# A change to a kernel

A Trainium2 kernel in raw Bass. Each change is traced through the code before it is run; then its result is given, and at the end why.

## The inputs

From the reference program:

~~~python
D_MODEL = 1024
BATCH = 1
SEQ = 256
DEPTH = 2
GRID_W = 64
CTX_LEN = 256
N_MIXERS = 2
N_RET_LAYERS = (DEPTH + 1) // 2
N_DIFF_LAYERS = DEPTH // 2
RET_HEADS = 4
RET_DK = D_MODEL // RET_HEADS
RET_DV = 2 * RET_DK
RET_CHUNK = 128
RET_IN = 2 * RET_HEADS * RET_DK + 3 * RET_HEADS * RET_DV
DIFF_HEADS = 8
DIFF_D = D_MODEL // (2 * DIFF_HEADS)
DIFF_Q_BLOCK = 128
FFN_HIDDEN = ((8 * D_MODEL // 3 + 127) // 128) * 128
CONV_W = 3
ROPE_BASE = 10000.0
EPS = 1e-6
DEPTH_2 = 1
HEAD_DIM = 64
N_HEADS_A = 8
N_HEADS_B = 8
D_A = N_HEADS_A * HEAD_DIM
D_B = N_HEADS_B * HEAD_DIM
N_IDX_HEADS = 8
IDX_DIM = 64
D_RNN = 512
N_RNN_BLOCKS = 8
RNN_BLOCK = D_RNN // N_RNN_BLOCKS
CONV_WIDTH = 4
LRU_C = 8.0
D_FF = 4 * D_MODEL
MOBA_BLOCK = 256
MOBA_TOPK = 3
DSA_MAX_TOPK = 256
Q_BLOCK = 128
N_BUCKETS = 32
MAX_DISTANCE = 128
N_BRANCHES = 3
N_ATTN_HEADS = N_HEADS_A + N_HEADS_B
NEG = -1e30
D_IN = sum(IN_SPLITS)
IN_OFFSETS = tuple(int(o) for o in np.cumsum(IN_SPLITS)[:-1])
def setup_inputs(seed=0):
    out = dict(first_inputs(seed))
    for name, value in second_inputs(seed + 1).items():
        if name != "x":
            out[name + "_2"] = value
    return out
def setup_inputs(seed=0):
    import zlib
    import numpy as np
    out = dict(_drawn_inputs(seed))
    spreads = {}
    factors = {'diff_lq1': 2.963,
     'diff_lk1': 4.29,
     'diff_lq2': 2.922,
     'diff_lk2': 3.953,
     'ffn_conv_b': 5.168,
     'b_r_2': 8.0,
     'b_i_2': 4.522}
    for name, (base, spread) in spreads.items():
        noise = np.random.default_rng([zlib.crc32(name.encode()), seed]).standard_normal(out[name].shape)
        drawn = base * np.exp(spread * noise) if base else spread * noise
        out[name] = __import__('jax').numpy.asarray(drawn.astype(out[name].dtype))
    for name, factor in factors.items():
        out[name] = (out[name] * factor).astype(out[name].dtype)
    return out
~~~

## The kernel

This version passes the check below. Parts that the changes do not touch are left out, as marked.

~~~python
import math
from contextlib import ExitStack
import numpy as np
import concourse.bass as bass
from concourse import mybir
ALU = mybir.AluOpType
ACT = mybir.ActivationFunctionType
AX = mybir.AxisListType
F32 = mybir.dt.float32
F32R = mybir.dt.float32r
BF16 = mybir.dt.bfloat16
P = 128
D = 1024
KD = D // P
SEQ, CTX = 256, 256
TOK = SEQ + CTX
EPS = 1e-6
NEG = -1e30
RH, RDK, RDV = 4, 256, 512
FH = 2816
FT = FH // P
DH, DD = 8, 64
# ... lines 23 to 28 left out
UNIT = 1024
SLOTS = 4
# ... lines 31 to 40 left out
    half = width // 2
# ... lines 42 to 50 left out
def shape_constants():
# ... lines 52 to 57 left out
    dc, ds = rope_tables(DD)
# ... lines 59 to 91 left out
class Track:
    def __init__(self, eng):
        self.eng, self.n, self.i, self.per, self.start, self.last = eng, {}, None, {}, {}, None
# ... lines 95 to 97 left out
    def mark(self, ins, sem):
        ins.then_inc(sem, 1)
        self.n[sem.name] = self.n.get(sem.name, 0) + 1
        self.last = sem
    def settle(self):
        self.eng.wait_ge(self.last, self.value(self.last))
    def enter(self, i, per):
        self.i, self.per, self.start = i, {s.name: c for s, c in per.items()}, dict(self.n)
    def leave(self, rounds):
        for name in set(self.n) | set(self.per):
            grown = self.n.get(name, 0) - self.start.get(name, 0)
            assert grown == self.per.get(name, 0), (name, grown, self.per.get(name, 0))
            self.n[name] = self.n.get(name, 0) + (rounds - 1) * grown
        self.i, self.per = None, {}
class Count:
    def __init__(self):
        self.base, self.i, self.per, self.start = 0, None, 0, 0
    def now(self):
        return self.base if self.i is None else self.base + self.i * self.per
    def next(self):
        v = self.now()
        self.base += 1
        return v
    def enter(self, i, per):
        self.i, self.per, self.start = i, per, self.base
    def leave(self, rounds):
        assert self.base - self.start == self.per, (self.base, self.start, self.per)
        self.base += (rounds - 1) * self.per
        self.i = None
def ds(i, n):
    return slice(i, i + n) if isinstance(i, int) else bass.ds(i, n)
def build(nc, a, out):
    ctx = ExitStack()
    with ctx:
        def sb(name, shape, dt=F32):
            return ctx.enter_context(nc.sbuf_tensor(name, shape, dt))
        def sem(name):
            return ctx.enter_context(nc.semaphore(name))
# ... lines 136 to 138 left out
        wh = sb("wh", [P, SLOTS, UNIT], F32R)
        wl = sb("wl", [P, SLOTS, UNIT], F32R)
        uh = sb("uh", [P, KD, TOK], F32R)
        ul = sb("ul", [P, KD, TOK], F32R)
# ... lines 143 to 146 left out
        junk = sb("junk", [P, D], BF16)
        ident = sb("ident", [P, P])
# ... lines 149 to 157 left out
        st = sb("st", [P, 72])
        lgt = sb("lgt", [P, 5, 12])
        lamt = sb("lamt", [P, 8])
        lamq = sb("lamq", [P, 4, DD])
        epsc = sb("epsc", [P, 1])
# ... lines 163 to 165 left out
        ps = ctx.enter_context(nc.psum_tensor("ps", [P, 8, 512], F32))
        def area(kb, *shape):
            n = int(np.prod(shape))
            o = int(kb * 256)
            assert o + n <= ARENA, (kb, shape)
            v = arena[:, o:o + n]
            if len(shape) == 1:
                return v
            names = "abcd"[:len(shape)]
            return v.rearrange(f"p ({' '.join(names)}) -> p {' '.join(names)}",
                               **dict(zip(names[1:], shape[1:])))
# ... lines 177 to 197 left out
        hid3 = area(0, MT, SEQ)
        lin = area(60, 2, 2, TOK)
        ah8, al8 = (v[:, :, :].rearrange("p j (k n) -> p (j k) n", k=2) for v in (ah, al))
        dqk = area(0, 4, 512)
# ... lines 202 to 208 stand in the diff
        dcos = kdif[:, 0:128].rearrange("p (a b) -> p a b", a=2)
        dsin = kdif[:, 128:256].rearrange("p (a b) -> p a b", a=2)
        qkt5 = area(0, 5, 4, SEQ)
# ... lines 212 to 249 left out
        raw_loaded = [sem(f"raw_loaded{j}") for j in range(SLOTS)]
        hi_done = sem("hi_done")
        lo_done = sem("lo_done")
        ak_hi, ak_lo = sem("ak_hi"), sem("ak_lo")
        unit_used = sem("unit_used")
        turned = sem("turned")
        act_evac = sem("act_evac")
        emptied = sem("emptied")
        act_own = sem("act_own")
        vec_own = sem("vec_own")
# ... lines 260 to 270 left out
        rows_done = sem("rows_done")
# ... lines 272 to 282 left out
        qk_rot = sem("qk_rot")
# ... lines 284 to 288 left out
        mix_loaded, causal_loaded = sem("mix_loaded"), sem("causal_loaded")
        out_stored = sem("out_stored")
        lam_loaded, lam_dots, lam_exp = sem("lam_loaded"), sem("lam_dots"), sem("lam_exp")
# ... lines 292 to 297 stand in the diff
        lru_sq, lru_root = sem("lru_sq"), sem("lru_root")
        yc_ready = sem("yc_ready")
        yc_hi, yc_lo = sem("yc_hi"), sem("yc_lo")
# ... lines 301 to 303 left out
        S_RETO = 4 + 8 * RH + 4
# ... lines 305 to 310 left out
        def _(sp):
            S = Count()
            def load(parts):
                s = S.next()
                for j in range(SLOTS):
                    if not (isinstance(s, int) and s == 0):
                        sp.wait_ge(lo_done, s * SLOTS + (j - SLOTS + 1))
# ... lines 318 to 410 left out
        def _(pe):
            S, G, A = Count(), Count(), Count()
            def open_group():
                half = 4 * (G.base % 2)
                g = G.next()
                if not (isinstance(g, int) and g < 2):
                    pe.wait_ge(emptied, g - 1)
                return half
            def three(o, lh, ll, rh, rl, first, last):
                pe.matmul(o, lh, rh, start=first, stop=False)
                pe.matmul(o, lh, rl, start=False, stop=False)
                return pe.matmul(o, ll, rh, start=False, stop=last)
            def units(fresh=False):
                s = S.next()
                for j in range(SLOTS):
                    pe.wait_ge(lo_done, s * SLOTS + (j + 1))
                    if fresh:
                        pe.wait_ge(u_low, SLOTS * (turned_norms[0] - 1) + (j + 1))
                    yield j
            def step_tokens(tiles, n=512, skip=lambda t: 0, fresh=False):
                hb = open_group()
                for j in units(fresh):
                    for k in range(2):
                        for t in tiles:
                            c = skip(t)
                            rh, rl = (w[:, j, k * n + c:(k + 1) * n] for w in (wh, wl))
                            f = 2 * j + k
                            mm = three(ps[:, hb + t, c:n], uh[:, f, t * P:(t + 1) * P], ul[:, f, t * P:(t + 1) * P],
                                       rh, rl, f == 0, f == KD - 1)
                    mm.then_inc(unit_used, 1)
            def step_features(n, fresh=False):
                hb = open_group()
                for j in units(fresh):
# ... lines 444 to 449 left out
                    mm.then_inc(unit_used, 1)
            def step_ada():
                hb = open_group()
                for j in units():
# ... lines 454 to 459 left out
                    mm.then_inc(unit_used, 1)
            def step_down(bank0, tiles, first, last, late=True, kt=None, half=False, src=None, finish=False):
# ... lines 462 to 465 left out
                for p, some in enumerate(passes):
                    for j in range(SLOTS):
                        if p == 0:
                            pe.wait_ge(lo_done, s * SLOTS + (j + 1))
                            if late:
                                pe.wait_ge(ak_lo, x * SLOTS + (j + 1))
# ... lines 472 to 480 left out
                        if p == len(passes) - 1:
                            mm.then_inc(unit_used, 1)
                        elif j == SLOTS - 1:
                            mm.then_inc(rows_done, 1)
            def turn_rows(batch, n, loads):
                pe.wait_ge(rows_loaded[batch % 2], 16 * loads)
                hb = open_group()
                pe.transpose(ps[:, hb, 0:n], rows[0:n, batch % 2, :], ident[0:n, 0:n]).then_inc(turned, 1)
            turned_norms = [0]
            def turn_normed(nt):
# ... lines 491 to 500 left out
                for part in range(2):
# ... lines 502 to 505 left out
                    for half in range(2):
# ... lines 507 to 511 left out
                        if part:
                            mm.then_inc(turned, 1)
# ... lines 514 to 516 left out
            def keep_clock(o, n):
                for _ in range(n):
                    pe.matmul(o, ident[:, :], ident[:, :], start=True, stop=True)
            def all_emptied():
                pe.wait_ge(emptied, G.now())
# ... lines 522 to 525 left out
            def turn_sums(c):
# ... lines 527 to 530 left out
                mm.then_inc(turned, 1)
# ... lines 532 to 539 left out
            pe.matmul(ps[0:16, hb, 0:384], tab, hot, start=True, stop=True).then_inc(turned, 1)
            turn_normed(4)
            def attend(v0, reads):
# ... lines 543 to 547 left out
                mm.then_inc(turned, 1)
            def turn_gated():
                for pairs in range(2):
# ... lines 551 to 555 left out
                    mm.then_inc(turned, 1)
            def head(h, before):
# ... lines 558 to 563 left out
                pe.wait_ge(qk_rot, h + 1)
# ... lines 565 to 568 left out
                mm.then_inc(turned, 1)
# ... lines 570 to 579 left out
                mm.then_inc(turned, 1)
# ... lines 581 to 583 left out
                pe.wait_ge(emptied, G.now() - 1)
# ... lines 585 to 597 left out
            pe.wait_ge(y_ready, RH)
            turn_gated()
            def project(nt, steps, late=True, src=None, half_last=False, kt=0):
                halves = [open_group() for _ in range(nt // 2)]
                bank0 = lambda t: halves[t // 2] + 2 * (t % 2)
                tiles = range(nt)
                k = lambda s: None if late else kt + 4 * s
                step_down(bank0, tiles, True, False, late, k(0), src=src)
                if steps > 2 and late:
                    with pe.Fori(0, steps - 2) as i:
                        S.enter(i, 1)
                        A.enter(i, 1)
                        step_down(bank0, tiles, False, False)
                    S.leave(steps - 2)
                    A.leave(steps - 2)
                step_down(bank0, tiles, False, True, late, k(steps - 1), half_last, src=src, finish=True)
            project(4, 4)
            turn_normed(4)
            with pe.Fori(0, 5) as i:
                S.enter(i, 2)
                G.enter(i, 2)
                step_features(TOK, fresh=True)
                step_features(TOK)
            S.leave(5)
            G.leave(5)
            step_features(TOK)
# ... lines 624 to 687 stand in the diff
                G.enter(i, 2)
                step_features(SEQ, fresh=True)
                step_features(SEQ)
            S.leave(5)
            G.leave(5)
            step_features(SEQ)
            project(2, 6, half_last=True)
# ... lines 695 to 709 left out
            mm.then_inc(turned, 1)
# ... lines 711 to 720 left out
            mm.then_inc(turned, 1)
# ... lines 722 to 724 left out
            for t, n in ((1, SEQ), (0, P)):
# ... lines 726 to 731 left out
                mm.then_inc(turned, 1)
                if t == 1:
                    step_tokens(range(2))
            def attend_scores(n):
                z, g = n // 2, n % 2
                hb = open_group()
                for t, bank, n in ((1, 0, SEQ), (0, 2, P)):
                    for x in range(4):
                        r, m = head_rows(4 * g + x)
                        i = x // 2
                        mm = pe.matmul(ps[:, hb + bank + x % 2, i * n:(i + 1) * n], qkt5[r, 2 * z, m, t * P:(t + 1) * P],
# ... lines 743 to 749 stand in the diff
                    o = (x % 2) * SEQ
                    pe.transpose(ps[:, hb + x // 2, o:o + P], e[:, 1024 + x * P:1024 + (x + 1) * P], ident[:, :])
                    pe.transpose(ps[:, hb + x // 2, o + P:o + SEQ], e[:, x * SEQ:x * SEQ + P], ident[:, :])
                    mm = pe.transpose(ps[:, hb + 2, x * P:(x + 1) * P], e[:, x * SEQ + P:(x + 1) * SEQ], ident[:, :])
                mm.then_inc(turned, 1)
            def attend_values(n, probabilities):
# ... lines 756 to 768 left out
                mm.then_inc(turned, 1)
# ... lines 770 to 777 left out
            values = G.now()
            pe.wait_ge(yc_lo, 1)
            for lh8, ll8, kt in ((ah8, al8, 0), (ah8, al8, 4), (uh[:, :, SEQ:TOK], ul[:, :, SEQ:TOK], 0)):
                if kt == 4:
                    pe.wait_ge(emptied, values)
# ... lines 783 to 790 left out
            mm.then_inc(turned, 1)
# ... lines 792 to 800 left out
            G.leave(4)
            project(2, 8)
        @block.scalar
        def _(act):
            T = Track(act)
            W, S, Q = Count(), Count(), Count()
# ... lines 807 to 817 stand in the diff
                    T.mark(act.activation(wh[:, j, 0:size], raw[:, j, 0:size], ACT.Copy), hi_done)
                    if late:
                        T.mark(act.activation(ah[:, j, 0:n], late(j), ACT.Copy), ak_hi)
            def step_full():
                half = 4 * (par.base % 2)
                par.next()
                T.settle()
                act.wait_ge(unit_used, S.next() * SLOTS + SLOTS)
                return half
            def group_full():
                half = 4 * (par.base % 2)
                par.next()
                T.settle()
                act.wait_ge(turned, Q.next() + 1)
                return half
# ... lines 833 to 835 left out
            def read_ada(row=1):
                hb = step_full()
                if not (isinstance(par.now(), int) and S.now() == 1):
                    act.wait_ge(ada_stored, 16 * ada.now())
# ... lines 840 to 842 left out
            def rms(tiles, src, width, cols, waits=None):
                for t in tiles:
                    if waits:
                        waits(t)
                    if T.last is not None:
                        T.settle()
                    T.mark(act.activation(junk[:, 0:width], src(t), ACT.Square, scale=float(width) ** -0.5,
                                          accum_out=st[:, cols[0] + t:cols[0] + t + 1]), act_own)
                T.settle()
                n = len(tiles)
                return act.activation(st[:, cols[1] + tiles[0]:cols[1] + tiles[0] + n],
                                      st[:, cols[0] + tiles[0]:cols[0] + tiles[0] + n], ACT.Sqrt, bias=epsc[:, 0:1])
# ... lines 855 to 919 left out
            def head(h, k, before):
# ... lines 921 to 930 left out
                for z in range(2):
                    T.mark(act.activation(dec[:, z, :], kdist[:, z, :], ACT.Exp,
                                          scale=lgt[:, 4, ds(h + 4 * z, 1)]), (act_own, decay_exp)[z])
# ... lines 934 to 968 left out
            def project(nt, steps, source, after, last_size=UNIT):
# ... lines 970 to 985 left out
            def rows_full(part):
                if part == 0:
                    projections[0] += 1
                    act.wait_ge(rows_done, projections[0])
                else:
                    act.wait_ge(unit_used, S.now() * SLOTS)
# ... lines 992 to 1006 left out
            def read_ffn(ft, n):
                p = par.base % 2
                hb = step_full()
                for m in range(2):
                    T.mark(act.activation(lin[:, p, m, 0:n], ps[:, hb + 2 + m, 0:n], ACT.Identity,
                                          scale=conv_col(n, ft + (FT + m)), bias=conv_col(n, ft + (3 * FT + m))),
                           (act_own, ffn_lin)[m])
                act.wait_ge(ffn_conv, F.next() + 1)
# ... lines 1015 to 1033 left out
            after = par.now()
            skip_group()
            project(4, 6, lambda k: hid[:, k, :], after, 512)
            shift0[0] = 0
# ... lines 1038 to 1088 stand in the diff
            prep(2)
            first = par.now()
            with act.Fori(0, 5) as i:
                for c, n in ((W, 2), (S, 2), (par, 2), (F, 2)):
                    c.enter(i, n)
                T.enter(i, {hi_done: 8, act_evac: 2, act_own: 2, ffn_lin: 2})
# ... lines 1095 to 1134 left out
            for m in range(4):
                T.mark(act.activation(xcv[:, m, :], ps[:, hb + m, 0:SEQ], ACT.Identity,
                                      scale=gcol[:, CW0 + 12 + m:CW0 + 13 + m], bias=gcol[:, CB0 + m:CB0 + m + 1]),
# ... lines 1138 to 1157 left out
            for t, n in ((1, SEQ), (0, P)):
                hb = group_full()
                if t == 0:
                    act.wait_ge(emptied, par.now() - 2)
                banks = 4 if n == SEQ else 2
                T.mark(act.activation(rl[:, 0:banks * 2, :], ps[:, hb:hb + banks, :].rearrange("p b (x n) -> p (b x) n", x=2),
                                      ACT.Relu), act_evac)
                if t == 1:
                    act.wait_ge(lru_arg, 1)
                    T.mark(act.activation(la, rt, ACT.Exp, scale=-1.0), act_own)
                    T.mark(act.activation(lt, rt, ACT.Tanh), lru_fun)
                    take_gate(1)
            indexed = par.now()
            act.wait_ge(lru_sq, 1)
# ... lines 1172 to 1178 stand in the diff
                    T.mark(act.activation(e[:, c0:c0 + w], e[:, c0:c0 + w], ACT.Exp, bias=st[:, c + x:c + 1 + x],
                                          accum_out=st[:, c + 8 + x:c + 9 + x]), exp_done if x == 7 else act_own)
            act.wait_ge(yc_ready, 1)
            T.mark(act.activation(uh[:, 0:4, SEQ:TOK], gy, ACT.Copy), yc_hi)
# ... lines 1183 to 1226 left out
            act.wait_ge(emptied, par.now())
# ... lines 1228 to 1242 left out
        def _(vec):
            T = Track(vec)
            W, S, Q, par, E = Count(), Count(), Count(), Count(), Count()
            norms = [0]
            def split(size=UNIT, late=None, n=0, units=range(SLOTS)):
                s = W.next() if units[-1] == SLOTS - 1 else W.now()
                x = A.next() if late else None
                for j in units:
                    vec.wait_ge(hi_done, s * SLOTS + (j + 1))
                    T.mark(vec.tensor_tensor(wl[:, j, 0:size], raw[:, j, 0:size], wh[:, j, 0:size], ALU.subtract), lo_done)
                    if late:
                        vec.wait_ge(ak_hi, x * SLOTS + (j + 1))
                        T.mark(vec.tensor_tensor(al[:, j, 0:n], late(j), ah[:, j, 0:n], ALU.subtract), ak_lo)
            def step_full():
                half = 4 * (par.base % 2)
                par.next()
                T.settle()
                vec.wait_ge(unit_used, S.next() * SLOTS + SLOTS)
                return half
            def group_full():
                half = 4 * (par.base % 2)
                par.next()
                T.settle()
                vec.wait_ge(turned, Q.next() + 1)
                return half
# ... lines 1268 to 1270 left out
            def act_read():
                vec.wait_ge(act_evac, E.next() + 1)
            def close():
                act_read()
                tick(emptied)
# ... lines 1276 to 1304 left out
            def prep(nt, gain0, scale0):
                for k in range(nt // 2):
                    if scale0 is None:
                        ins = vec.tensor_copy(acol[:, k, :], gcol[:, gain0:gain0 + 8])
                    else:
                        ins = vec.scalar_tensor_tensor(out=acol[:, k, :], in0=mcol[:, k, scale0:scale0 + 8], scalar=1.0,
# ... lines 1311 to 1335 left out
            def own(ins):
                T.mark(ins, vec_own)
                T.settle()
# ... lines 1339 to 1374 left out
            A = Count()
# ... lines 1376 to 1386 left out
            def head(h, k, before):
# ... lines 1388 to 1425 left out
                for z, blocks in enumerate((FWD_BLOCKS, BWD_BLOCKS)):
                    o = 0
                    for n, (kt, q0, w, d0) in enumerate(blocks):
                        last = z == 1 and n == len(blocks) - 1
# ... lines 1430 to 1471 left out
            def project(nt, steps, source, gate_dmas, last_size=UNIT):
# ... lines 1473 to 1515 left out
            def read_ffn(ft, n):
# ... lines 1517 to 1519 left out
                vec.wait_ge(ffn_lin, F.next() + 1)
# ... lines 1521 to 1554 left out
            for z in range(2):
                own(vec.tensor_tensor(lamq[:, z, :], lamq[:, z, :], lamq[:, 2 + z, :], ALU.mult))
                T.mark(vec.tensor_reduce(lamt[:, z:z + 1], lamq[:, z, :], AX.X, ALU.add), (vec_own, lam_dots)[z])
            vec.wait_ge(lam_exp, 1)
# ... lines 1559 to 1573 stand in the diff
                                                 s3[:, :, x, :].unsqueeze(1).to_broadcast([P, 8, 2, 16]), ALU.mult), vec_own)
                T.settle()
                T.mark(vec.tensor_tensor(dqk[:, 0:2, :], dqk[:, 0:2, :], drot, ALU.add), vec_own)
# ... lines 1577 to 1639 stand in the diff
            prep(2, 48, 32)
            with vec.Fori(0, 5) as i:
                for c, n in ((W, 2), (S, 2), (par, 2), (F, 2), (E, 2)):
                    c.enter(i, n)
                T.enter(i, {lo_done: 8, emptied: 2, vec_own: 6, ffn_conv: 2})
# ... lines 1645 to 1968 left out
~~~

## The check

Each version is built for the chip and then run in the instruction-level simulator with its race detector on. The run must end, and the outputs must be finite and agree with the reference within bounds. A version can fail by a data race, a semaphore race, a deadlock, NaN or inf, wrong values, a read of memory that it has not written, or a refusal by the build. The simulator fills memory that was never written with NaN and refuses most reads of bytes that still belong to an earlier tile.

## Change 1, to the kernel above

~~~diff
--- before.py
+++ after.py
@@ -202,7 +202,7 @@
         drot = area(8, 2, 512)
         dqt = area(12, 2, SEQ)
         dkt = area(14, 2, TOK)
-        dv = area(18, 4, 256)
+        dvs = [area(18, 4, 256), area(40, 4, 256)]
         dpr = area(22, 2, 4, TOK)
         dpt = area(60, 2, 4, SEQ)
         dy = area(38, 2, 2, P)
@@ -292,6 +292,12 @@
         exp_done = sem("exp_done")
         nmax_ready = sem("nmax_ready")
         prob_ready = sem("prob_ready")
+        dqk_turned, dqkt_ready = sem("dqk_turned"), sem("dqkt_ready")
+        dscored, dmax_ready = sem("dscored"), sem("dmax_ready")
+        dexp_done, dprob_ready = sem("dexp_done"), sem("dprob_ready")
+        dprob_turned, dpt_ready = sem("dprob_turned"), sem("dpt_ready")
+        dvalued, drms_done, dy_ready = sem("dvalued"), sem("drms_done"), sem("dy_ready")
+        dy_turned, dyt_hi, dyt_lo = sem("dy_turned"), sem("dyt_hi"), sem("dyt_lo")
         xc_lin = sem("xc_lin")
         lru_arg = sem("lru_arg")
         lru_fun = sem("lru_fun")
@@ -624,64 +630,148 @@
             turn_rows(5, 96, 13)
             project(4, 6, half_last=True)
             turn_normed(4)
-            def attend_pair(i, steps):
-                pe.wait_ge(qk_rot, i + (RH + 1))
-                hb = open_group()
+            heads_q = 4 * (G.base % 2)
+            side = 4 - heads_q
+            def turn_qk(i):
+                pe.wait_ge(qk_rot, RH + i + 1)
                 for h in range(2):
                     for t in range(2):
-                        pe.transpose(ps[:, hb, h * SEQ + t * P:h * SEQ + (t + 1) * P], dqk[:, t, h * P:(h + 1) * P], ident[:, :])
+                        pe.transpose(ps[:, heads_q, h * SEQ + t * P:h * SEQ + (t + 1) * P], dqk[:, t, h * P:(h + 1) * P], ident[:, :])
+                for h in range(2):
                     for t in range(4):
-                        mm = pe.transpose(ps[:, hb + 1 + h, t * P:(t + 1) * P],
+                        mm = pe.transpose(ps[:, heads_q + 1 + h, t * P:(t + 1) * P],
                                           dqk[:, t, 256 + h * P:256 + (h + 1) * P], ident[:, :])
-                mm.then_inc(turned, 1)
-                pe.wait_ge(emptied, G.now())
+                mm.then_inc(dqk_turned, 1)
+            def score(i, h, t):
+                if (h, t) == (0, 0):
+                    pe.wait_ge(dqkt_ready, i + 1)
+                    pe.wait_ge(emptied, values_group[0])
+                elif (h, t) != (1, 0):
+                    pe.wait_ge(dexp_done, 4 * i + h + t)
+                elif i:
+                    pe.wait_ge(dyt_lo, i)
+                b = side if (h, t) == (1, 0) else side + 2
+                for c in range(2):
+                    r = slice(64 * c, 64 * c + 64)
+                    mm = pe.matmul(ps[:, b + c, :], dqt[r, h, t * P:(t + 1) * P], dkt[r, h, :], start=True, stop=True)
+                mm.then_inc(dscored, 1)
+            def turn_dprob(i, h, b):
+                pe.wait_ge(dprob_ready, 4 * i + 2 * h + 2)
+                for k in range(4):
+                    for t in range(2):
+                        c = (k % 2) * SEQ + t * P
+                        mm = pe.transpose(ps[:, b + k // 2, c:c + P], dpr[:, h, t, k * P:(k + 1) * P], ident[:, :])
+                mm.then_inc(dprob_turned, 1)
+            def values(i):
+                pe.wait_ge(dpt_ready, 2 * i + 2)
+                pe.wait_ge(emptied, values_group[0])
                 for h in range(2):
-                    hb = open_group()
-                    for t in range(2):
-                        for c in range(2):
-                            r = slice(64 * c, 64 * c + 64)
-                            mm = pe.matmul(ps[:, hb + 2 * c + t, :], dqt[r, h, t * P:(t + 1) * P], dkt[r, h, :],
-                                           start=True, stop=True)
-                    mm.then_inc(turned, 1)
-                if steps:
-                    step_tokens(range(4), 512, lambda t: 0 if t < 2 else 256)
-                for h in range(2):
-                    pe.wait_ge(prob_ready, i * 2 + (h + 1))
-                    hb = open_group()
-                    for k in range(4):
-                        for t in range(2):
-                            c = (k % 2) * SEQ + t * P
-                            mm = pe.transpose(ps[:, hb + k // 2, c:c + P], dpr[:, h, t, k * P:(k + 1) * P], ident[:, :])
-                    mm.then_inc(turned, 1)
-                for h in range(2):
-                    pe.wait_ge(emptied, G.now() - 1)
-                    hb = open_group()
                     for t in range(2):
                         for k in range(4):
-                            mm = pe.matmul(ps[:, hb, t * P:(t + 1) * P], dpt[:, h, k, t * P:(t + 1) * P],
-                                           dv[:, k, h * P:(h + 1) * P], start=k == 0, stop=k == 3)
-                    mm.then_inc(turned, 1)
-                outputs = G.now()
-                if steps:
-                    step_tokens(range(4), 256)
-                pe.wait_ge(emptied, outputs)
-                hb = open_group()
+                            mm = pe.matmul(ps[:, side + h, t * P:(t + 1) * P], dpt[:, h, k, t * P:(t + 1) * P],
+                                           dvs[i % 2][:, k, h * P:(h + 1) * P], start=k == 0, stop=k == 3)
+                    mm.then_inc(dvalued, 1)
+            def turn_dy(i):
+                pe.wait_ge(dy_ready, 2 * i + 2)
                 for h in range(2):
                     for t in range(2):
-                        mm = pe.transpose(ps[:, hb, h * SEQ + t * P:h * SEQ + (t + 1) * P], dy[:, h, t, :], ident[:, :])
-                mm.then_inc(turned, 1)
-                keep_clock(ps[:, hb + 3, 0:P], 6)
-            step_tokens(range(4), 512, lambda t: 0 if t < 2 else 256, fresh=True)
-            step_tokens(range(4), 256)
-            with pe.Fori(0, DH // 2 - 1) as i:
-                S.enter(i, 2)
-                G.enter(i, 10)
-                attend_pair(i, True)
-            S.leave(DH // 2 - 1)
-            G.leave(DH // 2 - 1)
-            attend_pair(DH // 2 - 1, False)
-            all_emptied()
-            project(2, 2, late=False)
+                        mm = pe.transpose(ps[:, side, h * SEQ + t * P:h * SEQ + (t + 1) * P], dy[:, h, t, :], ident[:, :])
+                mm.then_inc(dy_turned, 1)
+            values_group = [0]
+            def project_qk(i):
+                g = G.next()
+                if i:
+                    pe.wait_ge(dqkt_ready, i)
+                    if i > 1:
+                        pe.wait_ge(dpt_ready, 2 * i - 2)
+                else:
+                    pe.wait_ge(emptied, g - 1)
+                for j in units(i == 0):
+                    for k in range(2):
+                        f = 2 * j + k
+                        for t in range(4):
+                            c = 0 if t < 2 else 256
+                            mm = three(ps[:, heads_q + t, c:512], uh[:, f, t * P:(t + 1) * P], ul[:, f, t * P:(t + 1) * P],
+                                       wh[:, j, k * 512 + c:(k + 1) * 512], wl[:, j, k * 512 + c:(k + 1) * 512],
+                                       f == 0, f == KD - 1)
+                    mm.then_inc(unit_used, 1)
+                    yield j
+            def project_v(i):
+                g = G.next()
+                if i:
+                    pe.wait_ge(dexp_done, 4 * i)
+                else:
+                    pe.wait_ge(emptied, g - 1)
+                for j in units():
+                    for k in range(2):
+                        f = 2 * j + k
+                        for t in range(4):
+                            mm = three(ps[:, side + t, 0:256],
+                                       uh[:, f, t * P:(t + 1) * P], ul[:, f, t * P:(t + 1) * P],
+                                       wh[:, j, k * 256:(k + 1) * 256], wl[:, j, k * 256:(k + 1) * 256],
+                                       f == 0, f == KD - 1)
+                    mm.then_inc(unit_used, 1)
+                    yield j
+                values_group[0] = g + 1
+            def attend_early(p, j):
+                if j == 0:
+                    if p:
+                        values(p - 1)
+                    score(p, 0, 0)
+                elif j == 1:
+                    score(p, 0, 1)
+                    if p:
+                        turn_dy(p - 1)
+                elif j == 2:
+                    score(p, 1, 0)
+                    score(p, 1, 1)
+            def project_heads():
+                G.next()
+                pe.wait_ge(dqkt_ready, DH // 2)
+                pe.wait_ge(dpt_ready, DH - 2)
+                for s in range(2):
+                    base = S.next() * SLOTS
+                    for half in (range(0, 2), range(2, 4)):
+                        apart = s == 1 and half[0] == 2
+                        if apart:
+                            turn_dy(DH // 2 - 1)
+                        for z in ((0,), (1,)) if apart else ((0, 1),):
+                            for j in half:
+                                pe.wait_ge(lo_done, base + j + 1)
+                                k = 4 * s + j
+                                pe.wait_ge(dyt_lo, k // 2 + 1)
+                                for t in z:
+                                    for c in range(2):
+                                        mm = three(ps[:, heads_q + 2 * t + c, :], ah8[:, k, t * P:(t + 1) * P], al8[:, k, t * P:(t + 1) * P],
+                                                   wh[:, j, c * 512:(c + 1) * 512], wl[:, j, c * 512:(c + 1) * 512], k == 0, k == KD - 1)
+                                if 1 in z:
+                                    mm.then_inc(unit_used, 1)
+                                elif j == 3:
+                                    mm.then_inc(rows_done, 1)
+                                if not apart:
+                                    yield k
+            for i in range(DH // 2):
+                for j in project_qk(i):
+                    if i:
+                        attend_early(i - 1, j)
+                for j in project_v(i):
+                    if j == 1:
+                        turn_qk(i)
+                    elif i and j == 2:
+                        pe.wait_ge(dqkt_ready, i + 1)
+                        for h in range(2):
+                            turn_dprob(i - 1, h, heads_q + 2 * h)
+            last = DH // 2 - 1
+            for k in project_heads():
+                if k < 4:
+                    attend_early(last, k)
+                elif k == 4:
+                    pe.wait_ge(dexp_done, 4 * last + 3)
+                    turn_dprob(last, 0, side)
+                else:
+                    pe.wait_ge(dexp_done, 4 * last + 4)
+                    turn_dprob(last, 1, side + 2)
+                    values(last)
             turn_normed(2)
             with pe.Fori(0, 5) as i:
                 S.enter(i, 2)
@@ -743,7 +833,7 @@
                                        qkt5[r, 2 * z + 1, m, 0:n], start=True, stop=True)
                 mm.then_inc(turned, 1)
             def turn_probabilities(n):
-                pe.wait_ge(prob_ready, DH + n + 1)
+                pe.wait_ge(prob_ready, n + 1)
                 e = lg[:, n % 2, :]
                 hb = open_group()
                 for x in range(4):
@@ -807,11 +897,11 @@
             par = Count()
             A = Count()
             norms = [0]
-            def split(size=UNIT, late=None, n=0):
-                s = W.next()
+            def split(size=UNIT, late=None, n=0, units=range(SLOTS)):
+                s = W.next() if units[-1] == SLOTS - 1 else W.now()
                 if late:
                     A.next()
-                for j in range(SLOTS):
+                for j in units:
                     act.wait_ge(raw_loaded[j], s * 32 + 32)
                     if not (isinstance(s, int) and s == 0):
                         act.wait_ge(unit_used, s * SLOTS + (j - SLOTS + 1))
@@ -1038,51 +1128,74 @@
             prep(4)
             act.wait_ge(lam_dots, 1)
             T.mark(act.activation(lamt[:, 2:4], lamt[:, 0:2], ACT.Exp), lam_exp)
-            def take_qk(size):
-                split(size)
-                hb = step_full()
-                T.mark(act.activation(dqk[:, 2:4, 256:512], ps[:, hb + 2:hb + 4, 256:512], ACT.Copy), act_evac)
-            def take_v():
-                split()
-                hb = step_full()
-                T.mark(act.activation(dv[:, 0:2, :], ps[:, hb:hb + 2, 0:256], ACT.Copy), act_evac)
-            def attend_pair(i, steps):
-                hb = group_full()
-                T.mark(act.activation(dqt, ps[:, hb, :].rearrange("p (h n) -> p h n", h=2), ACT.Copy), act_own)
-                T.mark(act.activation(dkt[:, 0, :], ps[:, hb + 1, :], ACT.Copy), act_evac)
+            heads_q = 4 * (par.base % 2)
+            side = 4 - heads_q
+            def take_qk():
+                step_full()
+                T.mark(act.activation(dqk[:, 2:4, 256:512], ps[:, heads_q + 2:heads_q + 4, 256:512], ACT.Copy), act_evac)
+            def take_v(i):
+                step_full()
+                T.mark(act.activation(dvs[i % 2][:, 0:2, :], ps[:, side:side + 2, 0:256], ACT.Copy), act_evac)
+            def take_turned(i):
+                act.wait_ge(dqk_turned, i + 1)
+                T.mark(act.activation(dqt, ps[:, heads_q, :].rearrange("p (h n) -> p h n", h=2), ACT.Copy, scale=DD ** -0.5), act_own)
+                T.mark(act.activation(dkt, ps[:, heads_q + 1:heads_q + 3, :], ACT.Copy), dqkt_ready)
+            def exponents(i, h, t):
+                b = side if (h, t) == (1, 0) else side + 2
+                act.wait_ge(dmax_ready, 4 * i + 2 * h + t + 1)
+                for c in range(2):
+                    o = 4 * h + 2 * t + c
+                    T.mark(act.activation(dpr[:, h, 2 * c + t, :], ps[:, b + c, :], ACT.Exp, bias=st[:, 40 + o:41 + o],
+                                          accum_out=st[:, 48 + o:49 + o]), (act_own, dexp_done)[c])
+            def take_dprob(i, h, b):
+                act.wait_ge(dprob_turned, 2 * i + h + 1)
+                T.mark(act.activation(dpt[:, h, :, :], ps[:, b:b + 2, :].rearrange("p b (k n) -> p (b k) n", k=2), ACT.Copy), dpt_ready)
+            def rms_values(i):
                 for h in range(2):
-                    hb = group_full()
-                    act.wait_ge(nmax_ready, i * 2 + (h + 1))
-                    for b in range(4):
-                        T.mark(act.activation(dpr[:, h, b, :], ps[:, hb + b, :], ACT.Exp, scale=DD ** -0.5,
-                                              bias=st[:, 40 + 4 * h + b:41 + 4 * h + b],
-                                              accum_out=st[:, 48 + 4 * h + b:49 + 4 * h + b]),
-                               act_evac if b == 3 else act_own)
-                if steps:
-                    take_qk(512)
-                for h in range(2):
-                    hb = group_full()
-                    T.mark(act.activation(dpt[:, h, 0:2, :], ps[:, hb, :].rearrange("p (k n) -> p k n", k=2), ACT.Copy), act_evac)
-                for h in range(2):
-                    hb = group_full()
-                    T.mark(rms(range(2), lambda t: ps[:, hb, t * P:(t + 1) * P], P, (16 + 2 * h, 20 + 2 * h)), act_evac)
-                if steps:
-                    take_v()
-                hb = group_full()
-                T.mark(act.activation(ah8[:, ds(i * 2, 2), :], ps[:, hb, :].rearrange("p (h n) -> p h n", h=2), ACT.Copy,
-                                      scale=lamt[:, 5:6]), act_evac)
-            take_qk(512)
-            take_v()
-            with act.Fori(0, DH // 2 - 1) as i:
-                for c, n in ((W, 2), (S, 2), (Q, 8), (par, 10)):
-                    c.enter(i, n)
-                T.enter(i, {hi_done: 8, act_evac: 10, act_own: 11})
-                attend_pair(i, True)
-            for c in (W, S, Q, par):
-                c.leave(DH // 2 - 1)
-            T.leave(DH // 2 - 1)
-            attend_pair(DH // 2 - 1, False)
-            split()
+                    act.wait_ge(dvalued, 2 * i + h + 1)
+                    for t in range(2):
+                        o = 2 * h + t
+                        T.settle()
+                        T.mark(act.activation(junk[:, 0:P], ps[:, side + h, t * P:(t + 1) * P], ACT.Square,
+                                              scale=st[:, 56 + 2 * o:57 + 2 * o], accum_out=st[:, 16 + o:17 + o]), act_own)
+                T.settle()
+                T.mark(act.activation(st[:, 20:24], st[:, 16:20], ACT.Sqrt, scale=1.0 / P, bias=epsc[:, 0:1]), drms_done)
+            def take_dy(i):
+                act.wait_ge(dy_turned, i + 1)
+                T.mark(act.activation(ah8[:, 2 * i:2 * i + 2, :], ps[:, side, :].rearrange("p (h n) -> p h n", h=2), ACT.Copy,
+                                      scale=lamt[:, 5:6]), dyt_hi)
+            def attend_early(p, size):
+                if p:
+                    rms_values(p - 1)
+                split(size, units=range(0, 1))
+                exponents(p, 0, 0)
+                if p:
+                    take_dy(p - 1)
+                exponents(p, 0, 1)
+                split(size, units=range(1, 2))
+                exponents(p, 1, 0)
+                exponents(p, 1, 1)
+                split(size, units=range(2, 4))
+            for i in range(DH // 2):
+                if i:
+                    attend_early(i - 1, 512)
+                else:
+                    split(512)
+                take_qk()
+                split(units=range(0, 2))
+                take_turned(i)
+                split(units=range(2, 3))
+                if i:
+                    for h in range(2):
+                        take_dprob(i - 1, h, heads_q + 2 * h)
+                split(units=range(3, 4))
+                take_v(i)
+            last = DH // 2 - 1
+            attend_early(last, UNIT)
+            for h in range(2):
+                take_dprob(last, h, side + 2 * h)
+            rms_values(last)
+            take_dy(last)
             S.base += 2
             finish_rows(2)
             shift0[0] = 24
@@ -1172,7 +1285,7 @@
             T.mark(act.activation(lt, lt, ACT.Sqrt), lru_root)
             skip_group()
             def softmax(n):
-                act.wait_ge(nmax_ready, DH + n + 1)
+                act.wait_ge(nmax_ready, n + 1)
                 e, c = lg[:, n % 2, :], 40 + 16 * (n % 2)
                 for x in range(8):
                     c0, w = (x * SEQ, SEQ) if x < 4 else (1024 + (x - 4) * P, P)
@@ -1559,15 +1672,16 @@
             own(vec.tensor_tensor(lamt[:, 4:5], lamt[:, 3:4], lamt[:, 2:3], ALU.subtract))
             own(vec.tensor_scalar(lamt[:, 4:5], lamt[:, 4:5], -LAM_INIT, None, ALU.add))
             own(vec.tensor_scalar(lamt[:, 5:6], gcol[:, SUB0:SUB0 + 1], 1.0 - LAM_INIT, None, ALU.mult))
-            def take_qk(size):
-                split(size)
-                hb = step_full()
+            heads_q = 4 * (par.base % 2)
+            side = 4 - heads_q
+            def take_qk():
+                step_full()
                 for t in range(2):
-                    z4 = ps[:, hb + t, :].rearrange("p (z h x n) -> p z h x n", z=8, h=2, x=2)
+                    z4 = ps[:, heads_q + t, :].rearrange("p (z h x n) -> p z h x n", z=8, h=2, x=2)
                     r4 = drot[:, t, :].rearrange("p (z h x n) -> p z h x n", z=8, h=2, x=2)
                     s3 = dsin[:, t, :].rearrange("p (h x n) -> p h x n", h=2, x=2)
                     T.mark(vec.tensor_tensor(dqk[:, t, :].rearrange("p (z n) -> p z n", z=8),
-                                             ps[:, hb + t, :].rearrange("p (z n) -> p z n", z=8),
+                                             ps[:, heads_q + t, :].rearrange("p (z n) -> p z n", z=8),
                                              dcos[:, t, :].unsqueeze(1).to_broadcast([P, 8, 64]), ALU.mult), vec_own)
                     for x in range(2):
                         T.mark(vec.tensor_tensor(r4[:, :, :, x, :], z4[:, :, :, 1 - x, :],
@@ -1577,63 +1691,66 @@
                 act_read()
                 tick(qk_rot)
                 tick(emptied)
-            def take_v():
-                split()
-                hb = step_full()
-                T.mark(vec.tensor_copy(dv[:, 2:4, :], ps[:, hb + 2:hb + 4, 0:256]), vec_own)
+            def take_v(i):
+                step_full()
+                T.mark(vec.tensor_copy(dvs[i % 2][:, 2:4, :], ps[:, side + 2:side + 4, 0:256]), vec_own)
                 close()
-            def attend_pair(i, steps):
-                hb = group_full()
-                T.mark(vec.tensor_copy(dkt[:, 1, :], ps[:, hb + 2, :]), vec_own)
-                close()
+            def row_maxima(i, h, t):
+                b, o = side if (h, t) == (1, 0) else side + 2, 40 + 4 * h + 2 * t
+                vec.wait_ge(dscored, 4 * i + 2 * h + t + 1)
+                T.settle()
+                T.mark(vec.tensor_reduce(st[:, o:o + 2], ps[:, b:b + 2, :], AX.X, ALU.max, negate=True), dmax_ready)
+            def combine(i, h, t):
+                o = 4 * h + 2 * t
+                vec.wait_ge(dexp_done, 4 * i + 2 * h + t + 1)
+                T.settle()
+                own(vec.reciprocal(st[:, 56 + o:58 + o], st[:, 48 + o:50 + o]))
+                own(vec.scalar_tensor_tensor(out=st[:, 64 + o // 2:65 + o // 2], in0=st[:, 48 + o:49 + o], scalar=lamt[:, 4:5],
+                                             in1=st[:, 57 + o:58 + o], op0=ALU.mult, op1=ALU.mult))
+                T.mark(vec.scalar_tensor_tensor(out=dpr[:, h, t, :], in0=dpr[:, h, 2 + t, :], scalar=st[:, 64 + o // 2:65 + o // 2],
+                                                in1=dpr[:, h, t, :], op0=ALU.mult, op1=ALU.add), dprob_ready)
+            def scale_values(i):
+                vec.wait_ge(drms_done, i + 1)
+                T.settle()
+                own(vec.reciprocal(st[:, 24:28], st[:, 20:24]))
                 for h in range(2):
-                    hb = group_full()
-                    T.mark(vec.tensor_reduce(st[:, 40 + 4 * h:44 + 4 * h], ps[:, hb:hb + 4, :], AX.X, ALU.max), vec_own)
-                    T.settle()
-                    T.mark(vec.tensor_scalar(st[:, 40 + 4 * h:44 + 4 * h], st[:, 40 + 4 * h:44 + 4 * h], -(DD ** -0.5), None, ALU.mult), nmax_ready)
-                    close()
-                    o = 48 + 4 * h
-                    own(vec.reciprocal(st[:, o:o + 4], st[:, o:o + 4]))
-                    own(vec.tensor_scalar(st[:, o + 2:o + 4], st[:, o + 2:o + 4], lamt[:, 4:5], None, ALU.mult))
                     for t in range(2):
-                        T.mark(vec.tensor_scalar(dpr[:, h, 2 + t, :], dpr[:, h, 2 + t, :], st[:, o + 2 + t:o + 3 + t], None, ALU.mult), vec_own)
-                    T.settle()
-                    for t in range(2):
-                        T.mark(vec.scalar_tensor_tensor(out=dpr[:, h, t, :], in0=dpr[:, h, t, :], scalar=st[:, o + t:o + 1 + t],
-                                                        in1=dpr[:, h, 2 + t, :], op0=ALU.mult, op1=ALU.add), (vec_own, prob_ready)[t])
-                if steps:
-                    take_qk(512)
-                for h in range(2):
-                    hb = group_full()
-                    T.mark(vec.tensor_copy(dpt[:, h, 2:4, :], ps[:, hb + 1, :].rearrange("p (k n) -> p k n", k=2)), vec_own)
-                    close()
-                for h in range(2):
-                    hb = group_full()
-                    act_read()
-                    o = 24 + 2 * h
-                    own(vec.reciprocal(st[:, o:o + 2], st[:, o - 4:o - 2]))
-                    for t in range(2):
-                        T.mark(vec.tensor_scalar(dy[:, h, t, :], ps[:, hb, t * P:(t + 1) * P], st[:, o + t:o + 1 + t], None, ALU.mult),
-                               (vec_own, emptied)[t])
-                if steps:
-                    take_v()
-                hb = group_full()
-                act_read()
-                T.mark(vec.scalar_tensor_tensor(out=al8[:, ds(i * 2, 2), :], in0=ps[:, hb, :].rearrange("p (h n) -> p h n", h=2),
-                                                scalar=lamt[:, 5:6], in1=ah8[:, ds(i * 2, 2), :],
-                                                op0=ALU.mult, op1=ALU.subtract), emptied)
-            take_qk(512)
-            take_v()
-            with vec.Fori(0, DH // 2 - 1) as i:
-                for c, n in ((W, 2), (S, 2), (Q, 8), (par, 10), (E, 10)):
-                    c.enter(i, n)
-                T.enter(i, {lo_done: 8, emptied: 10, vec_own: 27, qk_rot: 1, nmax_ready: 2, prob_ready: 2})
-                attend_pair(i, True)
-            for c in (W, S, Q, par, E):
-                c.leave(DH // 2 - 1)
-            T.leave(DH // 2 - 1)
-            attend_pair(DH // 2 - 1, False)
-            split()
+                        o = 2 * h + t
+                        T.mark(vec.tensor_scalar(dy[:, h, t, :], ps[:, side + h, t * P:(t + 1) * P], st[:, 56 + 2 * o:57 + 2 * o],
+                                                 st[:, 24 + o:25 + o], ALU.mult, ALU.mult), (vec_own, dy_ready)[t])
+            def take_dy(i):
+                vec.wait_ge(dyt_hi, i + 1)
+                T.mark(vec.scalar_tensor_tensor(out=al8[:, 2 * i:2 * i + 2, :], in0=ps[:, side, :].rearrange("p (h n) -> p h n", h=2),
+                                                scalar=lamt[:, 5:6], in1=ah8[:, 2 * i:2 * i + 2, :],
+                                                op0=ALU.mult, op1=ALU.subtract), dyt_lo)
+            def attend_early(p, size):
+                row_maxima(p, 0, 0)
+                split(size, units=range(0, 1))
+                if p:
+                    scale_values(p - 1)
+                combine(p, 0, 0)
+                row_maxima(p, 0, 1)
+                if p:
+                    take_dy(p - 1)
+                combine(p, 0, 1)
+                split(size, units=range(1, 2))
+                row_maxima(p, 1, 0)
+                row_maxima(p, 1, 1)
+                combine(p, 1, 0)
+                combine(p, 1, 1)
+                split(size, units=range(2, 4))
+            for i in range(DH // 2):
+                if i:
+                    attend_early(i - 1, 512)
+                else:
+                    split(512)
+                take_qk()
+                split()
+                take_v(i)
+            last = DH // 2 - 1
+            attend_early(last, UNIT)
+            scale_values(last)
+            take_dy(last)
             S.base += 2
             take_gates(2, 2)
             finish_rows(2)
~~~

### Trace

1. The hunks, in order.
   - `dv` becomes `dvs`, two 4 KiB areas at 18 and 40 KiB.
   - Fourteen semaphores are added, `dqk_turned` to `dyt_lo`.
   - PE: the pair loop and `project(2, 2)` become unrolled `project_qk`, `project_v`, `attend_early` and `project_heads`, on fixed halves `heads_q` and `side`.
   - PE and ACT: the `prob_ready` and `nmax_ready` waits lose `DH`.
   - ACT: `split` takes `units`; the pair code is rewritten.
   - Vector: the pair code is rewritten, with `st` columns 40–67.

2. Arena and `st`. `dpr` covers 22–38 KiB, `dy` 38–40, `dvs[1]` 40–44, `dpt` 60–68. The areas behind `ah` and `al` are in omitted lines, so 40–44 is not proved free by print; no printed area of this phase overlaps it. The `st` reciprocals take 56–63 and the factors 64–67, inside 72.

3. Do the group counts still agree? PE takes 8 groups plus one in `project_heads`, 9. The old code took 2+30+8+1 = 41. Both are odd, so later parity holds. ACT and vector call `step_full` 8 times; `finish_rows` takes the ninth as before, on `heads_q`. `act_evac` rises 8 times and `act_read` is called 8 times. `turned` and `Q` both drop out. The old code raised `nmax_ready` and `prob_ready` 2 × 4 = `DH` times, so `n + 1` is the right new value.

4. Is there a missing split before `project_heads`, which needs two steps? Old splits: 2+6+1 = 9 for 10 steps. `take_qk(512)` splits 512 columns, yet PE's QK units read `2*512`. So the split runs one step ahead: 512 is the V step, and QK0's split lies earlier. New: `split(512)` for V0, a full split for QK1, and so on; round 3's full split is the first output step, and `attend_early(last, UNIT)` the second. That is 9 again. Partial splits use `W.now()` until the range ending in 3 takes `W.next()`. Counts match.

5. First round, i=0. `project_qk` waits `emptied` g−1, `project_v` likewise with its own g. `turn_qk(0)` follows V unit 1 and waits `qk_rot` RH+1, raised after `act_read`, so both readers have left `heads_q`. ACT's `split(units=range(0, 2))` needs V units 0 and 1 used, both before that point. `take_turned` raises `dqkt_ready` to 1. `project_qk(1)` then waits `dqkt_ready` 1.

6. Middle round: PE `project_qk(2)`, p=1. After unit 0, `values(0)` waits `dpt_ready` 2 and `emptied` through V1, and writes `side`, `side+1`. `score(1,0,0)` writes `side+2`, `side+3`. ACT runs `rms_values(0)`, splits unit 0 (QK2 unit 0 is used), then the exponents after `dmax_ready` 5. Vector: `row_maxima`, split 0, `scale_values(0)`, `combine`. At unit 1, `score(1,0,1)` waits `dexp_done` 5, and `turn_dy(0)` waits `dy_ready` 2. At unit 2, `score(1,1,0)` waits `dyt_lo` 1, freeing `side`; `score(1,1,1)` waits `dexp_done` 6, freeing `side+2`. ACT's last split wants QK2 units 2 and 3, which PE reaches unaided. No cycle forms.

7. Same round, V step. `project_v(2)` waits `dexp_done` 8, all of pair 1, so all four `side` banks are free. At j=2, `turn_dprob(1, h)` waits `dqkt_ready` 3 and `dprob_ready` 6 then 8, both already produced. ACT splits unit 2 before `take_dprob`; V unit 2's increment precedes the transposes. Vector's split of unit 3 follows ACT's. `project_qk(3)` waits `dpt_ready` 4, the evacuation of pairs 0 and 1. The banks are ordered.

8. Could ACT and vector touch one bank together? The Trainium skill's PSUM page says any two engines on one bank and quadrant at once collide, reads included. Exponents follow `dmax_ready`; the next maxima on `side+2` follow a score that waited `dexp_done`. `take_dy` on vector follows `dyt_hi`. `scale_values` follows `drms_done`. `take_qk` and `take_v` use different bank pairs. Every such pair is ordered.

9. Reuse in SBUF.
   - `take_v(2)` overwrites `dvs[0]`; PE issued `values(0)` before V2's units, and the wait is `unit_used`. The TensorE page says matmuls complete in program order.
   - `take_dprob(1)` overwrites `dpt` after `rms_values(0)` waited `dvalued` 2.
   - Exponents for pair 2 overwrite `dpr` after ACT waited `dprob_turned` 4.
   - `dy` is rewritten after vector waited `dyt_hi`.
   - `st[48:50]` is rewritten after `dmax_ready`, marked behind the settled `combine` reads.
   - `st[56:64]` is rewritten after `drms_done` and `scale_values`, or untouched columns are involved.
   - `dqt` and `dkt` are rewritten after all exponents of the previous pair.

   Each has its wait.

10. Same-engine reads on vector. The VectorE page warns that a statistic used by the next operation is stale without a semaphore. `combine` uses `own`, which settles, for the reciprocal and the factor; `scale_values` settles its reciprocal; ACT settles between each `Square` and before `Sqrt`. Covered.

11. Values. `dqt` carries `DD ** -0.5`; maxima are negated and used as bias. `combine` forms e0 + e1·lamt4·s0/s1, which is s0 times the old probability. `Square` is scaled by 1/s0, `Sqrt` uses 1/P and `epsc`, and `dy` multiplies by both reciprocals. The column for head h, tile t is `56 + 4h + 2t` on both engines. The old mathematics is kept.

12. Last trip, `project_heads`. It waits `dqkt_ready` 4 and `dpt_ready` 6, so `heads_q` is free. k=0..3 run `attend_early(3)`; k=4 needs `dyt_lo` 3, from `take_dy(2)` at unit 1. The split of step two needs only units of step one used. After k=4, `turn_dprob(3,0,side)` waits `dexp_done` 15; after k=5, the other head waits 16, then `values(3)` waits `dpt_ready` 8. `turn_dy(3)` waits `dy_ready` 8; k=6 waits `dyt_lo` 4. ACT needs nothing beyond `dprob_turned` 7 and 8, which precede. `rows_done` rises once, `unit_used` 8 times. `turn_normed` takes the `side` half next; `dyt_lo` 4 already cleared it.

13. Operands. All vector inputs start at partition 0; pointer scalars are F32 columns; each matmul output stays in one bank. `all_emptied` is gone, but step 12's waits replace it.

14. Forecast. The riskiest new access is `score(p,1,0)` overwriting `side` while pair p−1's outputs are still being drained; `elif i: pe.wait_ge(dyt_lo, i)` orders it. What remains open is omitted code, chiefly the owner of arena 40–44 KiB. The printed lines point to a clean run.

Verdict before the run: it passes the check (chance of passing: 86 in 100).

### Result

The version passed the check. It also gave the right result on a Trainium2 chip.

## Why change 1 passed

A near version failed with a data race:

~~~text
RaceCondition: Single-core race (core 0)
WRITE(st) without proper synchronization with prior op READ(st) which is DVE instruction #774, but this WRITE is only synchronized with DVE instructions through #773.
Prior Instruction I-11734 : DVE TensorScalarPtr wait:S[vec_own]>=268 out=[dt.float32@arena_set+9728:[[20224, 128], [1, 128]]] in=[dt.float32@ps_set:[[4096, 128], [1, 128]], dt.float32@st_set+56:[[72, 128], [1, 1]], dt.float32@st_set+24:[[72, 128], [1, 1]]] op0=AluOpType.mult reverse0=False op1=AluOpType.mult reverse1=False apply_transpose=False is_tensor_scalar_addr=False is_scalar_tensor_tensor=False is_tensor_tensor_scan=False negate_second_output=False  update:S[vec_own]++1
[cut]
~~~

From that version to this one:

~~~diff
--- before.py
+++ after.py
@@ -834,5 +834,5 @@
                 mm.then_inc(turned, 1)
             def turn_probabilities(n):
-                pe.wait_ge(prob_ready, DH + n + 1)
+                pe.wait_ge(prob_ready, n + 1)
                 e = lg[:, n % 2, :]
                 hb = open_group()
@@ -1286,5 +1286,5 @@
             skip_group()
             def softmax(n):
-                act.wait_ge(nmax_ready, DH + n + 1)
+                act.wait_ge(nmax_ready, n + 1)
                 e, c = lg[:, n % 2, :], 40 + 16 * (n % 2)
                 for x in range(8):
@@ -1704,4 +1704,5 @@
                 o = 4 * h + 2 * t
                 vec.wait_ge(dexp_done, 4 * i + 2 * h + t + 1)
+                T.settle()
                 own(vec.reciprocal(st[:, 56 + o:58 + o], st[:, 48 + o:50 + o]))
                 own(vec.scalar_tensor_tensor(out=st[:, 64 + o // 2:65 + o // 2], in0=st[:, 48 + o:49 + o], scalar=lamt[:, 4:5],
~~~

The place most easily broken is the reuse of `st` column 56 on the vector engine. In `attend_early` the vector engine runs `scale_values(p - 1)` and then `combine(p, 0, 0)`. The first reads `st[:, 56 + 2 * o:57 + 2 * o]` as a pointer scalar, column 56 for o = 0. The second opens with `own(vec.reciprocal(st[:, 56 + o:58 + o], ...))`, which writes columns 56 and 57.

`combine` first waits `dexp_done`, which ACT raises and which says nothing about the reads in `scale_values(p - 1)`. The four `dy` instructions are only marked, not settled. The line that closes it is the `T.settle()` after that wait in `combine`: `T.last` is then `dy_ready`, marked by the last `dy` instruction.

The near version lacked that line. Its message names I-11734, which reads `st_set+56` and `st_set+24` with bank 0 as input: the first `dy` instruction of `scale_values`. The writer was synchronized only through #773, likely the reciprocal of `st[:, 24:28]` that `own` settles. The writer is cut from the message; it is likely the reciprocal in `combine(p, 0, 0)`.

The rule, that on the vector engine a write must be synchronized with an earlier read of the same columns, comes from the message. The VectorE page measures only stale reads after writes, so harm on the chip is not run.

The trace in hindsight. The right outcome was reached, but the deciding line was not named. Step 9 says `st[56:64]` "is rewritten after drms_done and scale_values, or untouched columns are involved". Coming after `scale_values` is issue order only; the wait is the leading `T.settle()` in `combine`. Column 56 is touched by both, so the second half does not cover o = 0. Step 10 credits `own`, which settles after the write and does not guard it.

Step 12 is false at "ACT needs nothing beyond `dprob_turned` 7 and 8": `rms_values(last)` waits `dvalued` 7 and 8, and `take_dy(last)` waits `dy_turned` 4. PE raises both, and its own waits before them, `dpt_ready` 8 and `dy_ready` 8, need only what ACT issues ahead of these waits, so no deadlock follows. Step 6 is false at "which PE reaches unaided": unit 3 of QK2 comes after the waits of `score(1, 1, 0)` and `score(1, 1, 1)` on `dyt_lo` 1 and `dexp_done` 6. Neither of these needs ACT's last split, so again no cycle forms. Step 7's "both already produced" does not hold for `dqkt_ready` 3: ACT raises it only after `turn_qk(2)` in the same V step, so PE may have to wait for it.

Step 2 left the owner of 40 to 44 KiB open, and step 3 rested on omitted `finish_rows`; the passing run meets no fault there.

To carry over. When vector code is reordered so that a block reuses scratch columns which the block just before it on that engine reads as scalars, check for a settle before the first write; a wait on another engine's semaphore that does not cover those reads, or an `own` after the write, does not order it.
